# A change to a kernel

A Trainium2 kernel in raw Bass. Each change is traced through the code before it is run; then its result is given, and at the end why.

## The inputs

From the reference program:

~~~python
D_MODEL = 1024
BATCH = 1
SEQ = 256
DEPTH = 2
N_MIXERS = 2
N_REC_LAYERS = (DEPTH + 1) // 2
N_ATT_LAYERS = DEPTH // 2
EPS = 1e-6
D_RNN = D_MODEL
RG_BLOCKS = 4
RG_BW = D_RNN // RG_BLOCKS
CONV_W = 4
RG_C = 8.0
H_ATT = 16
D_QK = 64
D_V = 64
D_LAT = 128
H_IDX = 8
D_IDX = 64
TOPK_MAX = 256
Q_BLOCK = 128
ATT_SCALE = D_QK ** -0.5
IDX_W_SCALE = (H_IDX ** -0.5) * (D_IDX ** -0.5)
ATT_IN_SPLITS = [H_ATT * D_QK,
                 H_ATT * D_QK + D_LAT,
                 H_ATT * D_QK + D_LAT + H_IDX * D_IDX,
                 H_ATT * D_QK + D_LAT + H_IDX * D_IDX + D_IDX]
ATT_IN_DIM = ATT_IN_SPLITS[-1] + H_IDX
NUM_BUCKETS = 32
MAX_DISTANCE = 128
MAX_EXACT = NUM_BUCKETS // 2
D_FF = 4 * D_MODEL
DEPTH_2 = 1
GRID_W = 64
CTX_LEN = 256
D_BRANCH = D_MODEL // 2
NA_HEAD_DIM = 64
NA_HEADS = D_BRANCH // NA_HEAD_DIM
WIN_ROWS = 8
WIN_COLS = 16
Q_COLS = 16
BAND_COLS = min(Q_COLS + WIN_COLS, GRID_W)
SHORT_CONV_W = 3
CONF_CONV_W = 31
N_BRANCH = 3
NEG_INF = -1e30
def setup_inputs(seed=0):
    out = dict(first_inputs(seed))
    for name, value in second_inputs(seed + 1).items():
        if name != "x":
            out[name + "_2"] = value
    return out
def setup_inputs(seed=0):
    import zlib
    import numpy as np
    out = dict(_drawn_inputs(seed))
    spreads = {}
    factors = {'rec_b_a': 8.0,
     'rec_b_x': 8.0,
     'att_kv_norm_g': 7.488,
     'ctx_2': 2.742,
     'q_norm_g_2': 8.0,
     'k_norm_g_2': 8.0,
     'rpb_2': 52.912,
     'conv_conf_b_2': 8.0,
     'ln_conf_g_2': 5.851,
     'ln_conf_b_2': 25.811}
    for name, (base, spread) in spreads.items():
        noise = np.random.default_rng([zlib.crc32(name.encode()), seed]).standard_normal(out[name].shape)
        drawn = base * np.exp(spread * noise) if base else spread * noise
        out[name] = __import__('jax').numpy.asarray(drawn.astype(out[name].dtype))
    for name, factor in factors.items():
        out[name] = (out[name] * factor).astype(out[name].dtype)
    return out
~~~

## The kernel

This version passes the check below. Parts that the changes do not touch are left out, as marked.

~~~python
from contextlib import ExitStack
import numpy as np
import concourse.bass as bass
from concourse import mybir
F32, F32R = mybir.dt.float32, mybir.dt.float32r
ALU, AF, AX = mybir.AluOpType, mybir.ActivationFunctionType, mybir.AxisListType
NRAW, NW, NTT = 3, 4, 3
FIRST = (0, 2, 1, 3, 4, 6, 5, 7)
TN = [(t, n) for t in range(2) for n in range(2)]
def order():
    p = []
    xr = [(("xr", j), ("B", "rec_w_in", 0, 1024 + 256 * j)) for j in range(4)]
# ... lines 13 to 42 left out
def ada_order(l):
    return [(i, half, which) for i in range(4 if l else 8) for half in range(2) for which in range(1 if l else 2)]
def ada_prior(l, i, half, which):
    return (i - 1 + half, 1 - half, 0) if l else (i - 1, half, which)
# ... lines 47 to 52 left out
def columns():
    at = 0
# ... lines 55 to 69 left out
        self.kind, self.width, self.at = kind, WIDTH[kind], at
def chunks():
    out, i, m, at = {}, 0, 0, 0
    for key, piece in order():
# ... lines 74 to 81 left out
        self.sem, self.made, self.prior = sem, 0, prior
# ... lines 83 to 85 left out
    def at(self, *key):
        return self.sem, self.base + self.place[key]
    def made_so_far(self):
        return self.sem, self.base + self.made
    def tick(self, *key):
        self.made += 1
        assert self.place[key] == self.made, (key, self.made)
        assert self.prior is None or self.prior.made == len(self.prior.place), key
        return self.sem, 1
# ... lines 95 to 97 left out
    def wait_ge(self, sem, value):
        if self.seen.get(sem.name, 0) < value:
            self.e.wait_ge(sem, value)
            self.seen[sem.name] = value
class Memory:
    def __init__(self, nc, stack):
# ... lines 104 to 110 left out
        at = self.top
# ... lines 112 to 130 left out
        self.AD = self.tile("AD", [128, 2, 2048])
# ... lines 132 to 140 left out
        at = self.top
# ... lines 142 to 155 left out
        self.NB = self.tile("NB", [128, 2, 512])
        at = self.top
# ... lines 158 to 163 left out
        self.GT = self.tile("GT", [128, 1024])
# ... lines 165 to 176 left out
        self.J = self.tile("J", [128, 512])
        after = self.top
# ... lines 179 to 187 stand in the diff
        self.UU = self.tile("UU", [128, 4, 256])
# ... lines 189 to 192 left out
        self.CV2 = self.tile("CV2", [128, 2, 512])
        self.YB, self.YC = ([v[:, 4 * z:4 * z + 4, :] for v in self.XB] for z in range(2))
        self.banks = stack.enter_context(nc.psum_tensor("ps", [128, 8, 512], F32))
        self.PS = [self.banks[:, i, :] for i in range(8)]
# ... lines 197 to 200 left out
    def tile(self, name, shape, dt=F32):
        n = 4
        for d in shape[1:]:
            n *= d
        at, self.top = self.top, self.top + (n + 63) // 64 * 64
        self.highest = max(self.highest, self.top)
        assert self.top <= self.nc.sbuf_usable_end, name
        return self.nc.alloc_sbuf_tensor_at(name, shape, dt, offset=at)
    def stat(self, *key, n=1):
        if key not in self.stats:
# ... lines 211 to 218 left out
    def cc(self, name, i=0, n=1):
        return self.CP[:, self.C[name] + i:self.C[name] + i + n]
def two(tensor, j):
    return tensor[:, 2 * j:2 * j + 2, :].rearrange("p c s -> p (c s)")
def weights_of(M, c, col, n):
    return M.WH[:, c.s, col:col + n], M.WL[:, c.s, col:col + n]
def columns_matmul(T, M, S, key, x, bank, xready=None, parts=((0, 0), (0, 1), (1, 0), (1, 1))):
# ... lines 226 to 238 left out
def columns_wide(T, M, S, key, bank, second=None):
# ... lines 240 to 252 left out
def tokens_matmul(T, M, pairs, x, t, bank, n, first, last, col=0):
    xh, xl = x
    dst = M.PS[bank][:, col:col + n]
    for j, (c, at, k) in enumerate(pairs):
        h, l = weights_of(M, c, at, n)
        a, b = xh[:, k, t * 128:(t + 1) * 128], xl[:, k, t * 128:(t + 1) * 128]
        T.e.matmul(dst, a, h, start=first and j == 0, stop=False)
        T.e.matmul(dst, a, l, start=False, stop=False)
        made = T.e.matmul(dst, b, h, start=False, stop=last and j == len(pairs) - 1)
# ... lines 262 to 293 left out
def first_transposes(T, M, S, t):
    T.wait_ge(*S.ident.at())
    for n in range(2):
        T.wait_ge(*S.xn.at(0, t, n))
        for k in range(4 * n, 4 * n + 4):
            made = T.e.transpose(first_turned(M, k)[:, t * 128:(t + 1) * 128], M.XN[:, t, k * 128:(k + 1) * 128], M.cc("id", 0, 128))
        made.then_inc(*S.tr.tick(0, t, n))
def ada_rows(T, M, S, l, bank):
    n = 256 if l else 512
    T.wait_ge(*S.zeros.at("on"))
    T.wait_ge(*S.adacc.at(l, *ada_order(l)[-1]))
    for which in range(1 if l else 2):
        for q in range(4):
# ... lines 307 to 318 stand in the diff
        T.e.matmul(M.PS[3][:, 0:256], M.AR[:, 0, 0:128], M.AR[:, 0, 0:256], start=True, stop=True)
    T.wait_ge(*S.zeros.at("one"))
    T.wait_ge(S.grow, 16)
    for k in range(8):
        made = T.e.matmul(M.PS[1][:, 2 * k:2 * k + 2], M.GB[0:1, 0, k * 128:(k + 1) * 128], M.AR[0:1, 1, 0:2], start=True, stop=True)
    made.then_inc(*S.gcol.tick())
    T.e.matmul(M.PS[0][:, :], M.AR[:, 0, 0:128], M.AR[:, 0, :], start=True, stop=False).then_inc(*S.warm.tick())
# ... lines 326 to 348 left out
        made = columns_matmul(T, M, S, ("xr", j), M.XA, j) if j else first_piece()
        made.then_inc(*S.freed.tick("xr", j))
    def recurrence_gates(blk):
        T.wait_ge(S.ri_in[blk // 2], 16)
        for ch in (2 * blk, 2 * blk + 1):
            T.wait_ge(*S.conv.at(ch, 3))
# ... lines 355 to 396 left out
def up_by_tokens(T, M, S, l, j, t, halves=(0, 1)):
# ... lines 398 to 403 left out
        made = tokens_matmul(T, M, [(c, k * 256, k) for k in range(4 * a, 4 * a + 4)], M.XA, t, 4 + j, 256, a == 0, a == 1, t * 256)
# ... lines 405 to 416 left out
    up_by_tokens(T, M, S, l, 1, 0, halves=(0,))
    norm_transposes(T, M, S, k, 1)
    up_by_tokens(T, M, S, l, 1, 0, halves=(1,))
# ... lines 420 to 471 left out
DOTS = ((3, 5), (0, 4), (1, 2), (3, 5))
def tensor_dsa(T, M, S):
# ... lines 474 to 488 left out
    def key_weights(n):
        T.wait_ge(S.uk, 16)
        T.wait_ge(*S.res.at("mlp0", 1, n))
        for q in range(4):
            at = n * 512 + q * 128
            made = T.e.transpose(M.PS[2 + n][:, q * 128:(q + 1) * 128], M.UK[:, at:at + 128], M.cc("id", 0, 128))
# ... lines 495 to 499 left out
    T.wait_ge(*S.res.at("mlp0", 0, 0))
# ... lines 501 to 507 stand in the diff
        T.wait_ge(*S.xl.at(k, 1, t))
        T.e.transpose(M.PS[6 + t][:, 0:128], M.KC[:, t, 0:128], M.cc("id", 0, 128))
        T.e.transpose(M.PS[6 + t][:, 128:256], M.CN[:, t, :], M.cc("id", 0, 128)).then_inc(*S.kt.tick(t))
    def dots(m):
        banks = DOTS[m]
        T.wait_ge(*S.qiev.at(m // 2))
        for t in range(2):
# ... lines 515 to 521 stand in the diff
            for hp, b in zip((0, 64), banks):
                made = T.e.matmul(M.PS[b][:, a0:a1], M.QI[hp:hp + 64, m, q0:q0 + 128], M.KI[hp:hp + 64, 0:a1 - a0],
# ... lines 524 to 527 left out
    def keys(i):
        bank = (6, 7, 0, 4)[i]
# ... lines 530 to 541 left out
        made = columns_matmul(T, M, S, ("q", j), M.XA, (3, 0, 1, 2)[j], parts=parts)
# ... lines 543 to 547 left out
        for h2 in range(2):
# ... lines 549 to 552 left out
        for h2 in range(2):
# ... lines 554 to 565 left out
    def values(m):
# ... lines 567 to 572 left out
        at = 256 * (m % 2)
        for t, c0 in ((0, 0), (1, 128)):
# ... lines 575 to 578 left out
        made.then_inc(*S.pv.tick(m))
# ... lines 580 to 629 left out
def tensor_second(T, M, S):
    free = {b: S.res.at("mlp1", b // 2, b % 2) for b in range(4)}
    free[4], free[5], free[6], free[7] = S.up.at(1, 14), S.up.at(1, 14), S.up.at(1, 15), S.up.at(1, 15)
    def take(b):
        T.wait_ge(*free[b])
        return b
# ... lines 636 to 652 left out
    def head_turn(name, s, b):
# ... lines 654 to 659 left out
        free[b] = S.hev.at(name, s)
    def final_turn(t):
        for n in range(2):
            take(6 + n)
            T.wait_ge(*S.fxn.at(t, n))
            for q in range(4):
                at = n * 512 + q * 128
                made = T.e.transpose(M.PS[6 + n][:, q * 128:(q + 1) * 128], M.XN[:, t, at:at + 128], M.cc("id", 0, 128))
            made.then_inc(*S.ftr.tick(t, n))
# ... lines 669 to 678 stand in the diff
    free[2] = S.vev.at(2)
    head_turn("nk", 2, 4)
    final_turn(0)
    tokens("nv", M.XB, 3, 1, 3, cready)
    free[3] = S.vev.at(3)
# ... lines 684 to 686 left out
    free[0] = S.hnorm.at("nk", 0)
    tokens("nk", M.XA, 1, 1, 1, fready)
    free[1] = S.hnorm.at("nk", 1)
    tokens("nv", M.XA, 0, 0, 2, fready)
    free[2] = S.vev.at(0)
    head_turn("nk", 0, 4)
    tokens("nv", M.XA, 1, 1, 3, fready)
    free[3] = S.vev.at(1)
    head_turn("nk", 1, 5)
    tokens("nq", M.XA, 0, 0, 0, fready)
    free[0] = S.hnorm.at("nq", 0)
    tokens("nq", M.XA, 1, 1, 1, fready)
    free[1] = S.hnorm.at("nq", 1)
# ... lines 700 to 705 left out
        free[b] = S.zfree(key)
    def pair_logits(m, t):
        for h2 in range(2):
# ... lines 709 to 711 left out
        for h2 in range(2):
# ... lines 713 to 717 left out
        for h2 in range(2):
# ... lines 719 to 738 left out
        free[b] = S.yat.at(m)
# ... lines 740 to 775 left out
    def branch_gate(br, n):
        banks = []
# ... lines 778 to 781 left out
        for i in range(2):
# ... lines 783 to 790 left out
            tokens_matmul(T, M, pairs, M.XA, 1, banks[1], 512, i == 0, i == 1).then_inc(*S.freed.tick(*key))
# ... lines 792 to 806 left out
    def merged_turn(q):
        b = take(6 + q % 2)
        T.wait_ge(*S.merged.at(2, q))
        for c in range(4):
            made = T.e.transpose(M.PS[b][:, c * 128:(c + 1) * 128], two(M.MAC, q)[:, c * 128:(c + 1) * 128], M.cc("id", 0, 128))
        made.then_inc(*S.mtr.tick(q))
        free[b] = S.mtl.at(q)
# ... lines 814 to 816 left out
        T.wait_ge(*S.yal.at(k))
# ... lines 818 to 846 stand in the diff
        T.wait_ge(*S.cdiag.at(t))
    T.e.matmul(M.PS[4][:, 256:512], M.cc("ones", 0, 128), M.CV2[:, 0, 0:256], start=True, stop=True).then_inc(*S.crstd.tick())
# ... lines 849 to 872 left out
        made = last_block(j, 1)
# ... lines 874 to 895 left out
def high(A, M, S, *key, halves=(0, 1), whole=True):
# ... lines 897 to 902 left out
    for a in halves:
        sl = slice(a * h, (a + 1) * h)
        A.e.copy(M.WH[:, c.s, sl], M.RAW[:, c.r, sl]).then_inc(*S.hi.tick(key, a))
def square_sum(A, M, S, src, scale, *key):
    n = src.shape[-1]
    A.wait_ge(*S.ss.made_so_far())
    A.e.activation(M.J[:, 0:n], src, AF.Square, scale=scale, accum_out=M.stat("ss", *key)).then_inc(*S.ss.tick(*key))
# ... lines 910 to 925 left out
def norm_high(A, M, S, k, t, war=None):
# ... lines 927 to 932 left out
def scalar_rec(A, M, S, D):
# ... lines 934 to 957 left out
        for ch in (2 * j, 2 * j + 1):
            A.e.activation(M.XC[:, ch, :], M.XR[:, ch, 0:256], AF.Identity, scale=M.cc("cw", ch), bias=M.cc("cb", ch)).then_inc(*S.tap0.tick(ch))
    def decays(blk):
        A.wait_ge(*S.lam.at("hb"))
        for which in range(2):
# ... lines 963 to 965 left out
            for m in range(2):
                half_bias = M.lam2("HB")[:, 8 * which + 2 * blk + m:8 * which + 2 * blk + m + 1]
                A.e.activation(dst[:, blk, m * 256:(m + 1) * 256], M.PS[b][:, m * 256:(m + 1) * 256], AF.Tanh,
                               scale=0.5, bias=half_bias).then_inc(*S.sig.tick(blk, which, m))
        A.wait_ge(*S.lam.at("pc4"))
        for name, dst, func in (("NC4", M.AT, AF.Exp), ("PC4", M.SN, AF.Tanh)):
            for m in range(2):
                A.wait_ge(*S.sig.at(blk, 0, m))
                c4 = M.lam(name)[:, 2 * blk + m:2 * blk + m + 1]
                A.e.activation(dst[:, blk, m * 256:(m + 1) * 256], M.RT[:, blk, m * 256:(m + 1) * 256], func,
                               scale=c4, bias=c4).then_inc(*S.decay.tick(blk, name, m))
# ... lines 977 to 1074 left out
        made = A.e.activation(tile[:, q * 128:(q + 1) * 128], M.PS[bank][:, q * 128:(q + 1) * 128], AF.Identity,
                              bias=M.ADA[:, kk, which:which + 1], scale=M.AB[:, which, kk:kk + 1])
    made.then_inc(*count.tick(*key))
def scalar_dsa(A, M, S):
# ... lines 1079 to 1133 left out
    for t in range(2):
        A.wait_ge(*S.kt.at(t))
        A.e.copy(M.KI[:, t * 128:(t + 1) * 128], M.PS[6 + t][:, 0:128])
        A.e.copy(M.CT[:, t * 128:(t + 1) * 128], M.PS[6 + t][:, 128:256]).then_inc(*S.kiev.tick(t))
# ... lines 1138 to 1184 left out
def scalar_second(A, M, S):
# ... lines 1186 to 1199 left out
    def head_out(name, s, b):
# ... lines 1201 to 1208 left out
        A.e.activation(dst, src, AF.Copy, scale=gain).then_inc(*S.hev.tick(name, s))
    def value(s, b):
        A.wait_ge(*(S.tok.at("nv", s) if s != 1 else S.freed.at("nv", 1)))
        A.e.copy(M.VV[:, s, :], M.PS[b][:, :]).then_inc(*S.vev.tick(s))
    def final_shift(t):
        for n in range(2):
            A.wait_ge(*S.ftr.at(t, n))
            A.wait_ge(*S.ab.at(0))
            A.wait_ge(*S.tt_free("fin", t, n))
# ... lines 1218 to 1224 stand in the diff
    high(A, M, S, "nv", 1)
# ... lines 1226 to 1248 left out
    def half_tanh(*key):
        A.wait_ge(*(S.gate.at(key[1], key[2] // 2) if key[0] == "bgate" and key[2] % 2 == 0 else S.freed.at(*key)))
        A.wait_ge(*S.tt_free(*key))
        A.e.activation(M.TT[:, S.tt[key], :], M.PS[S.bank[key]][:, :], AF.Tanh, scale=0.5).then_inc(*S.half.tick(*key))
    def plain(scale, *key):
        A.wait_ge(*S.freed.at(*key))
        A.wait_ge(*S.tt_free(*key))
        A.e.activation(M.TT[:, S.tt[key], :], M.PS[S.bank[key]][:, :], AF.Copy, scale=scale).then_inc(*S.plain.tick(*key))
    def exps(m, t):
        for h2 in range(2):
            A.wait_ge(*S.nttr.at(m, t, h2))
            A.e.activation(M.LG2[:, h2, :], M.LG2[:, h2, :], AF.Exp, bias=M.stat("nnm", m, t, h2), scale=-1.0,
                           accum_out=M.stat("nsum", m, t, h2)).then_inc(*S.nex.tick(m, t, h2))
        for h2 in range(2):
            A.wait_ge(*S.nrec.at(m, t, h2))
            A.e.activation(M.LG2[:, h2, :], M.LG2[:, h2, :], AF.Copy, scale=M.stat("nrc", m, t, h2)).then_inc(*S.npn.tick(m, t, h2))
    def turned(m, t):
        for h2 in range(2):
# ... lines 1267 to 1274 stand in the diff
        A.wait_ge(*S.yat.at(m))
        A.e.copy(M.YA[0][:, m, :], M.TT[:, S.tt["ya", m], 0:256]).then_inc(*S.yah.tick(m))
    def conv_first(j):
        A.wait_ge(*S.glu.at(j))
        for ch in (2 * j, 2 * j + 1):
            A.e.activation(M.UU[:, ch, :], M.GLP[:, ch, 0:256], AF.Identity, scale=M.cc("fw", ch), bias=M.cc("fb", ch)).then_inc(*S.utap0.tick(ch))
    def short_first(j):
        A.wait_ge(*S.cvp.at(j))
        for ch in (2 * j, 2 * j + 1):
            A.e.activation(M.CVO[:, ch, :], M.CVP[:, ch, 0:256], AF.Copy, scale=M.cc("sw", ch)).then_inc(*S.stap0.tick(ch))
    def ys_high(j):
        A.wait_ge(*S.ys.at(j))
        A.wait_ge(*S.freed.at("nv", 1))
        A.e.copy(two(M.YB[0], j), two(M.CVO, j)).then_inc(*S.ysh.tick(j))
# ... lines 1289 to 1340 left out
    high(A, M, S, "bout", 1, 0)
    ys_high(1)
# ... lines 1343 to 1348 stand in the diff
        A.wait_ge(*S.tt_free("ct", j))
        A.e.activation(M.TT[:, S.tt["ct", j], :], two(M.UU, j), AF.Tanh, scale=0.5).then_inc(*S.ctz.tick(j))
    def conformer_high(j):
        A.wait_ge(*S.yc.at(j))
        A.e.copy(two(M.YC[0], j), two(M.UU, j)).then_inc(*S.ych.tick(j))
    def merged_high(q):
        A.wait_ge(*S.mtr.at(q))
        A.e.activation(M.MT[0][:, q // 2 * 4:q // 2 * 4 + 4, q % 2 * 128:(q % 2 + 1) * 128], M.PS[6 + q % 2][:, :].rearrange("p (c s) -> p c s", c=4),
                       AF.Copy, scale=0.5).then_inc(*S.mth.tick(q))
# ... lines 1358 to 1363 left out
    high(A, M, S, "bgate", 0, 0)
# ... lines 1365 to 1372 stand in the diff
    half_tanh("bgate", 0, 1)
# ... lines 1374 to 1421 left out
def mean_square(D, M, S, k, t):
    D.e.tensor_scalar(M.stat("var", k, t), M.stat("ss", k, t, 0), M.stat("ss", k, t, 1), 1e-6, ALU.add, ALU.add).then_inc(*S.var.tick(k, t))
# ... lines 1424 to 1429 left out
        D.e.scalar_tensor_tensor(out=M.XN[:, t, sl], in0=M.X[:, t, sl], scalar=M.stat("rstd", k, t), in1=M.GB[:, k % 2, sl],
                                 op0=ALU.mult, op1=ALU.mult).then_inc(*S.xn.tick(k, t, n))
# ... lines 1432 to 1437 left out
def residual(D, M, S, stage, last, t, n):
    D.wait_ge(*(S.freed.at(*last) if (t, n) == (1, 1) else S.acc.at(stage, t, n)))
    sl = slice(n * 512, (n + 1) * 512)
    D.e.tensor_tensor(M.X[:, t, sl], M.PS[2 * t + n][:, :], M.X[:, t, sl], ALU.add).then_inc(*S.res.tick(stage, t, n))
# ... lines 1442 to 1493 left out
    D.e.scalar_tensor_tensor(out=M.CS[:, 1, :], in0=M.CS[:, 0, :], scalar=1.0, in1=M.CP[:, M.C["c"]:M.C["c"] + 16],
                             op0=ALU.add, op1=ALU.mult).then_inc(*S.silu.tick())
# ... lines 1496 to 1498 left out
def vector_rec(D, M, S):
# ... lines 1500 to 1506 left out
        made = D.e.memset(M.EO[:, which, which:which + 1], 1.0)
# ... lines 1508 to 1527 left out
        D.e.scalar_tensor_tensor(out=M.XA[1][:, k, :], in0=first_turned(M, k), scalar=M.stat("gcol", n=16)[:, 2 * k:2 * k + 1],
                                 in1=M.XA[0][:, k, :].bitcast(F32), op0=ALU.mult, op1=ALU.subtract).then_inc(*S.xl.tick(0, k))
# ... lines 1530 to 1533 left out
    def taps(j):
        for k in range(1, 4):
            for ch in (2 * j, 2 * j + 1):
                D.wait_ge(*(S.tap0.at(ch) if k == 1 else S.conv.at(ch, k - 1)))
                D.e.scalar_tensor_tensor(out=M.XC[:, ch, :], in0=M.XR[:, ch, k:k + 256], scalar=M.cc("cw", 8 * k + ch),
                                         in1=M.XC[:, ch, :], op0=ALU.mult, op1=ALU.add).then_inc(*S.conv.tick(ch, k))
    def drive(blk):
# ... lines 1541 to 1544 left out
        D.e.scalar_tensor_tensor(out=M.SN[:, blk, :], in0=M.RT[:, blk, :], scalar=1.0, in1=M.SN[:, blk, :],
                                 op0=ALU.add, op1=ALU.mult).then_inc(*S.drive.tick(blk))
        D.e.scalar_tensor_tensor(out=M.IT[:, blk, :], in0=M.IT[:, blk, :], scalar=1.0, in1=two(M.XC, blk),
                                 op0=ALU.add, op1=ALU.mult).then_inc(*S.ix.tick(blk))
# ... lines 1549 to 1566 left out
    def scan(j):
        D.wait_ge(*S.forced.at(j))
        for m in range(2):
            at = slice(m * 256, (m + 1) * 256)
            D.e.tensor_tensor_scan(M.XR[:, 2 * j + m, 0:256], M.AT[:, j, at], M.IT[:, j, at], 0.0, ALU.mult, ALU.add).then_inc(*S.scan.tick(j, m))
# ... lines 1572 to 1597 left out
    gated_low(2)
    gated(3)
# ... lines 1600 to 1615 stand in the diff
        at = 2 * i + half
        D.wait_ge(S.aw[at % 3], 16 * (at // 3 + 1 + (len(range(at % 3, 16, 3)) if l else 0)))
        src = M.AWS[l][at % 3]
        k = 2 * i + half if l else i
# ... lines 1620 to 1632 stand in the diff
def modulated_split(D, M, S, tile, x, made, high_count, low_count, t, n):
    D.wait_ge(*made)
# ... lines 1635 to 1639 left out
def vector_mlp(D, M, S, l, stage, last):
    k = 1 + 2 * l
    def square(j):
        D.wait_ge(*S.relu.at(l, j))
        if j >= 2:
# ... lines 1645 to 1647 left out
            D.e.tensor_tensor(r, M.banks[:, b:b + 2, 0:256], r, ALU.add).then_inc(*S.up.tick(l, j))
# ... lines 1649 to 1651 left out
        D.e.scalar_tensor_tensor(out=M.SQ[:, j % 2, :], in0=M.RL[:, j % 2, :], scalar=0.0, in1=M.RL[:, j % 2, :],
                                 op0=ALU.max, op1=ALU.mult).then_inc(*S.sq.tick(l, j))
# ... lines 1654 to 1677 left out
    hidden_low(1)
    sums(1, 1)
# ... lines 1680 to 1685 stand in the diff
        if l and j in (7, 11):
            context_split(j // 4 - 1)
# ... lines 1688 to 1701 left out
def vector_dsa(D, M, S):
    residual_norm(D, M, S, "mlp0", ("down", 0, 15), 2, ("ckv", 0), ("ckv", 1), ("qi", 0))
    def latent_variance(t):
        D.wait_ge(*S.ss.at("kv", t))
        D.e.tensor_scalar(M.stat("var", "kv", t), M.stat("ss", "kv", t), 1.0 / 128, 1e-6, ALU.mult, ALU.add).then_inc(*S.var.tick("kv", t))
    def latent_norm(t):
        D.wait_ge(*S.rstd.at("kv", t))
        D.e.scalar_tensor_tensor(out=M.CN[:, t, :], in0=M.KC[:, t, 128:256], scalar=M.stat("rstd", "kv", t), in1=M.cc("gkv", 0, 128),
                                 op0=ALU.mult, op1=ALU.mult).then_inc(*S.cn.tick(t))
# ... lines 1711 to 1716 left out
    head_weights(1)
# ... lines 1718 to 1724 stand in the diff
        for t, (a0, a1) in enumerate(SPANS):
# ... lines 1726 to 1738 left out
    for t, (a0, a1) in enumerate(SPANS):
        D.wait_ge(*S.score.at(7, t))
        D.e.tensor_tensor(M.SCO[:, a1 - 128:a1], M.SCO[:, a1 - 128:a1], M.cc("cmask", 0, 128), ALU.add).then_inc(*S.top.tick("masked", t))
# ... lines 1742 to 1753 left out
    def logits(h):
# ... lines 1755 to 1758 left out
        for t, (a0, a1) in enumerate(SPANS):
            D.e.tensor_tensor_reduce(M.LG[:, h % 4, a0:a1], M.PS[4 + h % 2][:, a0:a1], M.BI[:, h % 4, a0:a1], -1.0, 3e38,
                                     ALU.add, ALU.min, M.stat("nm", h, t)).then_inc(*S.ttr.tick(h, t))
# ... lines 1762 to 1784 left out
def vector_second(D, M, S):
# ... lines 1786 to 1802 left out
    def head_sums(name, s):
        D.wait_ge(*S.hsq.at(name, s))
        v = M.stat("hv", name, s, n=8)
        D.e.tensor_reduce(v, M.TT[:, S.tt[name, s], :].rearrange("p (h d) -> p h d", h=8), AX.X, ALU.add).then_inc(*S.hsum.tick(name, s))
        D.wait_ge(*S.hsum.at(name, s))
        D.e.tensor_scalar(v, v, 1.0 / 64, 1e-6, ALU.mult, ALU.add).then_inc(*S.hvar.tick(name, s))
# ... lines 1809 to 1824 left out
    final_norm(1)
# ... lines 1826 to 1832 stand in the diff
    head_norm("nk", 2, 0)
    second_norm(1)
    head_sums("nk", 3)
    for i in range(2):
        D.e.memset(M.NB[:, i, 256:512], 0.0).then_inc(*S.nbz.tick(i))
    D.wait_ge(S.rest, 16)
    D.e.tensor_scalar(M.stat("qg"), M.cc("qg"), 0.125, None, ALU.mult).then_inc(*S.qgain.tick())
# ... lines 1840 to 1866 left out
    def taps(n):
        for ch, k in left[:n]:
            D.wait_ge(*(S.utap0.at(ch) if k == 1 else S.tap.at(ch, k - 1)))
            D.e.scalar_tensor_tensor(out=M.UU[:, ch, :], in0=M.GLP[:, ch, k:k + 256], scalar=M.cc("fw", 4 * k + ch),
                                     in1=M.UU[:, ch, :], op0=ALU.mult, op1=ALU.add).then_inc(*S.tap.tick(ch, k))
        del left[:n]
    def glu(j):
# ... lines 1874 to 1876 left out
        D.e.scalar_tensor_tensor(out=M.GLP[:, 2 * j:2 * j + 2, 15:271], in0=b, scalar=1.0, in1=a, op0=ALU.add, op1=ALU.mult).then_inc(*S.glu.tick(j))
    def silu_twice(dst, *key):
        D.wait_ge(*S.half.at(*key))
        D.e.scalar_tensor_tensor(out=dst, in0=M.TT[:, S.tt[key], :], scalar=1.0, in1=M.PS[S.bank[key]][:, :],
                                 op0=ALU.add, op1=ALU.mult).then_inc(*S.silu2.tick(*key))
    def pair(m, t):
        for h2 in range(2):
# ... lines 1884 to 1891 left out
        for h2 in range(2):
# ... lines 1893 to 1899 left out
        D.e.scalar_tensor_tensor(out=M.TT[:, S.tt["ya", m], 0:256], in0=M.PS[S.bank["pv", m]][:, 0:256], scalar=0.5,
                                 in1=M.AZ[:, m, :], op0=ALU.mult, op1=ALU.mult).then_inc(*S.yat.tick(m))
# ... lines 1902 to 1918 left out
        for ch in (2 * j, 2 * j + 1):
# ... lines 1920 to 1925 left out
        D.e.scalar_tensor_tensor(out=two(M.CVO, j), in0=two(M.CVO, j), scalar=0.5, in1=M.TT[:, S.tt["sz", j], :],
                                 op0=ALU.mult, op1=ALU.mult).then_inc(*S.ys.tick(j))
# ... lines 1928 to 1989 left out
    def gated(br, q):
# ... lines 1991 to 1994 left out
        if br == 1:
            if q == 0:
                D.wait_ge(*S.npv.at(3))
            D.e.scalar_tensor_tensor(out=two(M.MAC, q), in0=tile, scalar=1.0, in1=src, op0=ALU.add, op1=ALU.mult).then_inc(*S.gated.tick(br, q))
        else:
            D.e.scalar_tensor_tensor(out=tile, in0=tile, scalar=1.0, in1=src, op0=ALU.add, op1=ALU.mult).then_inc(*S.gated.tick(br, q))
    def merged(br, q):
        D.wait_ge(*S.gated.at(br, q))
        D.wait_ge(*(S.merged.at(0, q) if br == 2 else S.gated.at(1, q)))
        D.e.tensor_tensor(two(M.MAC, q), two(M.MAC, q), M.TT[:, S.tt["bgate", br, q], :], ALU.add).then_inc(*S.merged.tick(br, q))
    def centre():
        D.wait_ge(*S.mean.at())
# ... lines 2007 to 2009 left out
    def spread():
        D.wait_ge(*S.vari.at())
        D.e.tensor_scalar(M.stat("cve", n=2), M.PS[4][:, 256:260].rearrange("p (t o) -> p t o", o=2)[:, :, 0], 1e-6, None, ALU.add).then_inc(*S.cvar.tick())
# ... lines 2013 to 2015 left out
            D.e.tensor_scalar(M.CV2[:, 0, t * 128:(t + 1) * 128], M.cc("id", 0, 128), M.stat("crs", n=2)[:, t:t + 1], 512.0,
                              ALU.mult, ALU.mult).then_inc(*S.cdiag.tick(t))
    def layer_norm():
# ... lines 2019 to 2023 left out
        for j in range(2):
            D.wait_ge(*S.lnv.at(j))
            for ch in (2 * j, 2 * j + 1):
                D.e.tensor_scalar(M.UU[:, ch, :], M.UU[:, ch, :], M.cc("lg", ch), M.cc("lb", ch), ALU.mult, ALU.add).then_inc(*S.ln.tick(ch))
    def conformer_out():
        for j in range(2):
            D.wait_ge(*S.ctz.at(j))
            D.e.scalar_tensor_tensor(out=two(M.UU, j), in0=M.TT[:, S.tt["ct", j], :], scalar=1.0, in1=two(M.UU, j),
                                     op0=ALU.add, op1=ALU.mult).then_inc(*S.cu.tick(j))
        for j in range(2):
            D.wait_ge(*S.cu.at(j))
            D.wait_ge(*S.silu2.at("cz", j))
            D.e.scalar_tensor_tensor(out=two(M.UU, j), in0=two(M.UU, j), scalar=0.25, in1=two(M.AZ, j), op0=ALU.mult, op1=ALU.mult).then_inc(*S.yc.tick(j))
    def conformer_low():
        for j in range(2):
            D.wait_ge(*S.ych.at(j))
            D.e.tensor_tensor(two(M.YC[1], j), two(M.UU, j), two(M.YC[0], j).bitcast(F32), ALU.subtract).then_inc(*S.ycl.tick(j))
    def merged_low(q):
        D.wait_ge(*S.mth.at(q))
# ... lines 2043 to 2054 stand in the diff
    taps(4)
    gated(1, 0)
# ... lines 2057 to 2064 left out
    low(D, M, S, "bout", 0, 0)
    gated(1, 3)
# ... lines 2067 to 2072 stand in the diff
    merged(0, 0)
    merged(0, 1)
# ... lines 2075 to 2077 left out
    gated(0, 2)
    gated(0, 3)
# ... lines 2080 to 2085 stand in the diff
    spread_diagonal()
    low(D, M, S, "bgate", 2, 1)
    layer_norm()
    silu_twice(two(M.AZ, 1), "cz", 1)
# ... lines 2090 to 2112 left out
    for t, n in TN:
        D.wait_ge(*S.acc.at("w2", t, n))
        D.wait_ge(*S.gtev.at(n))
        D.wait_ge(*S.tt_free("o", t, n))
        for part, (at, w) in enumerate(out_parts(t, n)):
# ... lines 2118 to 2123 left out
            D.e.tensor_tensor(tile, src, M.GT[:, sl], ALU.mult).then_inc(*S.om.tick(t, n, part))
            D.wait_ge(*S.om.at(t, n, part))
            D.e.tensor_tensor(M.X[:, t, sl], M.X[:, t, sl], tile, ALU.add).then_inc(*S.ox.tick(t, n, part))
# ... lines 2127 to 2134 left out
def pool_program(P, M, S):
    P.e.memset(M.cc("id", 0, 128), 0.0).then_inc(*S.cleared.tick())
# ... lines 2137 to 2191 left out
def sync_program(Y, M, S, D):
# ... lines 2193 to 2202 left out
        at = M.CH["ri", half].at
# ... lines 2204 to 2235 left out
        for h2 in range(2):
# ... lines 2237 to 2252 left out
    at = M.ORDER.index(("q", 0))
    for key in M.ORDER[4:at]:
        if key == ("up", 0, 6):
            gain(2)
        for at in ADA_LOADS[0].get(key[2], ()) if key[:2] == ("up", 0) else ():
# ... lines 2258 to 2273 left out
    for key, heads in ((("wo", 0), ()), (("wo", 1), ()), (("wo", 2), (4, 5, 6, 7)), (("wo", 3), (8, 9, 10, 11)), (("up", 1, 0), (12, 13, 14, 15)),
                       (("up", 1, 1), ())):
# ... lines 2276 to 2278 left out
    for key in M.ORDER[M.ORDER.index(("up", 1, 2)):M.ORDER.index(("nk", 0))]:
        if key == ("up", 1, 3):
            gain(4)
        for at in ADA_LOADS[1].get(key[2], ()) if key[:2] == ("up", 1) else ():
            if at == 0:
                Y.wait_ge(*S.pv.at(7))
# ... lines 2285 to 2292 left out
    for key in M.ORDER[M.ORDER.index(("nk", 0)):]:
# ... lines 2294 to 2298 left out
        if key in grid_after:
# ... lines 2300 to 2302 left out
        for part, (at, w) in enumerate(out_parts(t, n)):
# ... lines 2304 to 2312 left out
        return self.pool if key in self.pool.place else self.vector
    def at(self, *key):
        return self.of(key).at(*key)
    def tick(self, *key):
        return self.of(key).tick(*key)
def signals(nc, stack, M):
    def count(name, keys):
        return Count(stack.enter_context(nc.semaphore("s_" + name)), [k if isinstance(k, tuple) else (k,) for k in keys])
    def then(prior, keys):
        return Count(prior.sem, [k if isinstance(k, tuple) else (k,) for k in keys], prior)
    def landed(name):
        return stack.enter_context(nc.semaphore("d_" + name))
    S = Signals()
    one = [()]
    S.xin = [landed(f"x{t}") for t in range(2)]
    S.raw = [landed(f"raw{r}") for r in range(NRAW)]
    S.g, S.bi = [landed(f"g{i}") for i in range(2)], [landed(f"bi{i}") for i in range(4)]
    S.aw = [landed(f"aw{i}") for i in range(3)]
    S.cx, S.nb = [landed(f"cx{t}") for t in range(2)], [landed(f"nb{i}") for i in range(2)]
    S.rest, S.uk, S.uv, S.out = (landed(n) for n in ("rest", "uk", "uv", "out"))
    S.grow, S.first, S.ri_in = landed("grow"), landed("first"), [landed(f"ri{i}") for i in range(2)]
    split = [(key, a) for key in M.SPLIT for a in range(2)]
    S.hi = count("hi", split)
    by_pool = [(key, a) for key, a in split if key in (("xr", 0), ("q", 2), ("q", 3))]
    S.lo = Lows(count("lo", [k for k in split if k not in by_pool]), count("lo_pool", by_pool))
    S.freed = count("freed", M.SPLIT)
    layers, blocks, heads = range(2), range(4), range(16)
    norms = [(k, t, n) for k in range(4) for t, n in TN]
    S.acc = count("acc", [(s, t, n) for s in ("rec", "mlp0", "dsa", "mlp1", "w2") for t, n in TN[:3]] + [("w2", 1, 1)])
# ... lines 2342 to 2348 stand in the diff
    S.kt = then(S.kv, range(2))
    S.dots = then(S.kt, blocks)
    S.ukt, S.kd, S.vd = count("keys_weights", range(2)), count("heads_keys", blocks), count("heads_values", [(1, 0), (1, 1), (0, 0), (0, 1)])
    S.lg, S.pt, S.pv = count("lg", range(8)), count("pt", heads), count("pv", range(8))
# ... lines 2353 to 2358 left out
    S.gate = count("gate", [(br, n) for br in (1, 0, 2) for n in range(2)])
    S.mtr = then(S.gate, blocks)
# ... lines 2361 to 2367 stand in the diff
    S.xrev, S.tap0 = count("xrev", blocks), count("tap0", range(8))
    S.sig = count("sig", [(blk, which, m) for blk in blocks for which in range(2) for m in range(2)])
    halves = [(blk, m) for blk in blocks for m in range(2)]
    S.decay = count("decays", [(blk, name, m) for blk in blocks for name in ("NC4", "PC4") for m in range(2)])
    S.sqrt = then(S.decay, blocks)
    S.gelu, S.ybh = (count(n, blocks) for n in ("gelu", "ybh"))
    S.arow = count("arow", layers)
    hidden = [(l, j) for l in layers for j in range(16)]
# ... lines 2376 to 2400 left out
    rows = [(k, t) for k in range(3) for t in range(2)]
# ... lines 2402 to 2405 left out
    S.silu = count("conditions", one)
    S.cm = then(S.silu, range(2))
    S.conv = count("conv", [(ch, k) for j in blocks for k in range(1, 4) for ch in (2 * j, 2 * j + 1)])
    S.drive, S.forced = count("drives", blocks), count("forced", blocks)
    S.ix, S.scan = count("ix", blocks), count("scan", halves)
# ... lines 2411 to 2417 stand in the diff
    S.top = then(S.score, [("masked", t) for t in range(2)] + [(w, r, t) for r in range(8) for w in ("top", "struck") for t in range(2)])
    S.mask = then(S.top, range(2))
# ... lines 2420 to 2422 left out
    S.qgain = count("constants", one)
    S.pads = then(S.qgain, one)
# ... lines 2425 to 2433 left out
    S.cvar = then(S.centred, one)
    S.cdiag = then(S.cvar, range(2))
    S.lnv = then(S.cdiag, range(2))
    S.ln = then(S.lnv, blocks)
    S.cu = then(S.ln, range(2))
# ... lines 2439 to 2445 stand in the diff
    S.ident = then(S.cleared, one)
    S.rstd = count("rstd", rows + [("kv", 0), ("kv", 1), (3, 0), (3, 1), ("ctx", 0), ("ctx", 1), ("fin", 0), ("fin", 1), ("mod", 0), ("mod", 1)])
    S.asq = count("asq", blocks)
    S.crs = then(S.asq, one)
    S.pn = count("pn", [(h, t) for h in heads for t in range(2)])
    S.hrstd = count("hrstd", by_head)
    turns = [("ga", 0), ("gb", 0), ("ga", 1), ("gb", 1), ("az", 0), ("az", 1), ("pv", 0), ("sc", 0), ("sv", 0), ("sc", 1), ("pv", 1),
             ("sv", 1), ("sb", 0), ("pv", 2), ("sz", 0), ("sb", 1), ("sz", 1), ("pv", 3)]
# ... lines 2454 to 2525 left out
def host_weights(i):
    parts = []
    for kind, name, layer, a in plan():
# ... lines 2529 to 2536 left out
        elif kind == "Q":
            if name == "w_in_2":
                k0, c0 = layer, a
# ... lines 2540 to 2550 left out
def host_constants(i):
# ... lines 2552 to 2562 left out
    sel = np.zeros((128, 8), np.float32)
# ... lines 2564 to 2589 left out
def host_biases(i):
# ... lines 2591 to 2595 left out
    c0 = np.clip(qc - 8, 0, 48)
# ... lines 2597 to 2625 left out
~~~

## The check

Each version is built for the chip and then run in the instruction-level simulator with its race detector on. The run must end, and the outputs must be finite and agree with the reference within bounds. A version can fail by a data race, a semaphore race, a deadlock, NaN or inf, wrong values, a read of memory that it has not written, or a refusal by the build. The simulator fills memory that was never written with NaN and refuses most reads of bytes that still belong to an earlier tile.

## Change 1, to the kernel above

~~~diff
--- before.py
+++ after.py
@@ -179,9 +179,10 @@
         self.CM = self.tile("CM", [128, 8, 2])
         self.EO = self.tile("EO", [128, 2, 32])
         self.AR = self.tile("AR", [128, 2, 512])
-        self.ADA = self.tile("ADA", [128, 24, 2])
+        self.ADA = self.tile("ADA", [128, 16, 2])
         self.CS = self.tile("CS", [128, 2, 16])
         self.AB = self.tile("AB", [128, 2, 8])
+        self.GR = self.tile("GR", [128, 256])
         self.PP = [self.P2[:, :, :], self.AR[:, :, :].rearrange("p a (k s) -> p (a k) s", k=2)]
         self.top = tmp
         self.GLP = self.tile("GLP", [128, 4, 286])
@@ -307,12 +308,12 @@
             made = T.e.matmul(M.PS[bank][32 * q:32 * q + 32, 0:n], M.EO[:, which, :], M.AD[:, which, q * n:(q + 1) * n],
                               start=which == 0, stop=l == 1 or which == 1)
     made.then_inc(*S.ada.tick("rows", l))
-def ada_columns(T, M, S, l, bank):
-    T.wait_ge(*S.arow.at(l))
+def ada_columns(T, M, S, bank):
+    T.wait_ge(*S.arow.at(0))
     T.wait_ge(S.rest, 16)
-    for m in range(2 if l else 4):
-        made = T.e.matmul(M.PS[bank][:, 8 * m:8 * m + 8], M.AR[:, l, m * 128:(m + 1) * 128], M.cc("sel", 0, 8), start=True, stop=True)
-    made.then_inc(*S.ada.tick("columns", l))
+    for m in range(4):
+        made = T.e.matmul(M.PS[bank][:, 8 * m:8 * m + 8], M.AR[:, 0, m * 128:(m + 1) * 128], M.cc("sel", 0, 8), start=True, stop=True)
+    made.then_inc(*S.ada.tick("columns", 0))
 def tensor_rec(T, M, S):
     T.wait_ge(*S.zeros.at("ar"))
     for i in range(2):
@@ -501,7 +502,7 @@
     ckv(1, 0)
     T.wait_ge(*S.res.at("mlp0", 0, 1))
     columns_matmul(T, M, S, ("qi", 0), M.XA, 1).then_inc(*S.freed.tick("qi", 0))
-    ada_columns(T, M, S, 0, 5)
+    ada_columns(T, M, S, 5)
     for t in range(2):
         T.wait_ge(*S.kc.at(t))
         T.wait_ge(*S.cn.at(t))
@@ -515,7 +516,7 @@
             T.wait_ge(*S.kiev.at(t))
         if m == 0:
             T.wait_ge(*S.uktev.at(1))
-            T.wait_ge(*S.adac.at(0))
+            T.wait_ge(*S.adac.at())
         elif m == 3:
             T.wait_ge(*S.rlh.at(1))
         for a0, a1, q0 in ((0, 128, 0), (128, 384, 128)):
@@ -669,10 +670,9 @@
             free[6 + n] = S.fev.at(t, n)
     take(6)
     ada_rows(T, M, S, 1, 6)
+    free[6] = S.arow.at(1)
     tokens("nk", M.XB, 2, 0, 0, cready)
     free[0] = S.hnorm.at("nk", 2)
-    ada_columns(T, M, S, 1, 6)
-    free[6] = S.adac.at(1)
     tokens("nk", M.XB, 3, 1, 1, cready)
     free[1] = S.hnorm.at("nk", 3)
     tokens("nv", M.XB, 2, 0, 2, cready)
@@ -818,29 +818,25 @@
     for n in range(2):
         branch_gate(1, n)
         branch(1, n, M.YB, short_ready)
-    for n in range(2):
-        take(6 + n)
-        for q in range(4):
-            T.wait_ge(*S.gdiag.at(n, q))
-        T.e.matmul(M.PS[6 + n][:, :], M.cc("ones", 0, 128), M.NB[:, n, :], start=True, stop=True).then_inc(*S.gt.tick(n))
-        free[6 + n] = S.gtev.at(n)
+    T.wait_ge(*S.arow.at(1))
+    for q in range(4):
+        take(4 + q)
+    for q in range(4):
+        row = slice(32 * q, 32 * q + 1)
+        made = T.e.matmul(M.PS[4 + q][:, 0:256], M.cc("ones", 0, 128)[row, :], M.GR[row, :], start=True, stop=True, tile_position=(32 * q, 0))
+    made.then_inc(*S.gt.tick())
+    for q in range(4):
+        free[4 + q] = S.gtev.at(q // 2)
     for n in range(2):
         branch_gate(0, n)
         branch(0, n, M.YA, attended)
     take(4)
-    for ch in range(4):
-        T.wait_ge(*S.tap.at(ch, 30))
-    for ch in range(4):
-        made = T.e.matmul(M.PS[4][:, 0:256], M.cc("ones", 0, 128), M.UU[:, ch, :], start=ch == 0, stop=ch == 3)
-    made.then_inc(*S.mean.tick())
+    T.wait_ge(*S.usum.at(1))
+    T.e.matmul(M.PS[4][:, 0:256], M.cc("ones", 0, 128), M.CV2[:, 1, 0:256], start=True, stop=True).then_inc(*S.mean.tick())
     z("cz", 0)
-    for j in range(2):
-        T.wait_ge(*S.csq.at(j))
+    T.wait_ge(*S.qsum.at(1))
     for t in range(2):
-        for ch in range(4):
-            at = (ch % 2) * 256 + t * 128
-            made = T.e.matmul(M.PS[4][:, 256 + 2 * t:258 + 2 * t], M.CV2[:, ch // 2, at:at + 128], M.cc("ones", 0, 2),
-                              start=ch == 0, stop=ch == 3)
+        made = T.e.matmul(M.PS[4][:, 256 + 2 * t:258 + 2 * t], M.CV2[:, 1, t * 128:(t + 1) * 128], M.cc("ones", 0, 2), start=True, stop=True)
     made.then_inc(*S.vari.tick())
     z("cz", 1)
     for t in range(2):
@@ -1218,7 +1214,7 @@
             modulate(A, M, S.fev, M.TT[:, S.tt["fin", t, n], :], 6 + n, n, 0, (t, n))
     squares(0)
     A.wait_ge(*S.ada.at("rows", 1))
-    A.e.copy(M.AR[:, 1, 0:256], M.PS[6][:, 0:256]).then_inc(*S.arow.tick(1))
+    A.e.copy(M.GR[:, :], M.PS[6][:, 0:256]).then_inc(*S.arow.tick(1))
     high(A, M, S, "nv", 0)
     squares(1)
     squares_again(0)
@@ -1267,8 +1263,6 @@
             A.wait_ge(*S.npt.at(m, t, h2))
             if m:
                 A.wait_ge(*S.npv.at(m - 1))
-            elif h2:
-                A.wait_ge(*S.adac.at(1))
             src = M.PS[6 + h2][:, :].rearrange("p (k q) -> p k q", k=4)
             A.e.copy(M.PP[h2][:, :, t * 128:(t + 1) * 128], src).then_inc(*S.npev.tick(m, t, h2))
     def ya_high(m):
@@ -1343,6 +1337,7 @@
     def conformer_squares():
         for j in range(2):
             A.wait_ge(*S.centred.at(j))
+            A.wait_ge(*S.mean.at())
             A.e.activation(M.CV2[:, j, :], two(M.UU, j), AF.Square).then_inc(*S.csq.tick(j))
     def conformer_tanh(j):
         A.wait_ge(*S.ln.at(2 * j + 1))
@@ -1365,8 +1360,9 @@
     half_tanh("bgate", 1, 3)
     high(A, M, S, "bgate", 0, 1)
     for n in range(2):
-        A.wait_ge(*S.gt.at(n))
-        A.e.activation(M.GT[:, n * 512:(n + 1) * 512], M.PS[6 + n][:, :], AF.Copy, scale=512.0).then_inc(*S.gtev.tick(n))
+        A.wait_ge(*S.gt.at())
+        A.e.activation(M.GT[:, n * 512:(n + 1) * 512].rearrange("p (b s) -> p b s", b=2), M.banks[:, 4 + 2 * n:6 + 2 * n, 0:256], AF.Copy,
+                       scale=512.0).then_inc(*S.gtev.tick(n))
     high(A, M, S, "bout", 0, 0)
     half_tanh("bgate", 0, 0)
     high(A, M, S, "bgate", 0, 2)
@@ -1600,16 +1596,18 @@
     low(D, M, S, "wout", 3)
     gated_low(3)
 def scales(D, M, S):
-    D.wait_ge(*S.adac.at(0))
+    D.wait_ge(*S.adac.at())
     for which in range(2):
         D.e.scalar_tensor_tensor(out=M.AB[:, which, :], in0=M.ADA[:, 8:16, which], scalar=1.0, in1=M.cc("g2", 0, 8),
                                  op0=ALU.add, op1=ALU.mult).then_inc(*S.ab.tick(which))
-def ada_out(D, M, S, l, bank):
-    D.wait_ge(*S.ada.at("columns", l))
-    c0, m = (16, 2) if l else (0, 4)
-    D.e.tensor_tensor(M.ADA[:, c0:c0 + 4 * m, :].rearrange("p (q m) w -> p m q w", m=m),
-                      M.PS[bank][:, 0:8 * m].rearrange("p (m q w) -> p m q w", m=m, w=2),
-                      M.cc("bada", 2 * c0, 8 * m).rearrange("p (q m w) -> p m q w", m=m, w=2), ALU.add).then_inc(*S.adac.tick(l))
+def ada_out(D, M, S, bank):
+    D.wait_ge(*S.ada.at("columns", 0))
+    D.e.tensor_tensor(M.ADA[:, :, :].rearrange("p (q m) w -> p m q w", m=4), M.PS[bank][:, 0:32].rearrange("p (m q w) -> p m q w", m=4, w=2),
+                      M.cc("bada", 0, 32).rearrange("p (q m w) -> p m q w", m=4, w=2), ALU.add).then_inc(*S.adac.tick())
+def gate_bias(D, M, S):
+    D.wait_ge(*S.pv.at(7))
+    for c in range(8):
+        D.e.tensor_scalar(M.AD[:, 0, c * 128:(c + 1) * 128], M.cc("id", 0, 128), M.cc("bada", 32 + 2 * c), None, ALU.mult).then_inc(*S.gbias.tick(c))
 def ada_sums(D, M, S, l, left, n):
     for key in left[:n]:
         i, half, which = key
@@ -1620,13 +1618,11 @@
         col = 0 if l else half * 1024
         dst = M.AD[:, which, col:col + 1024]
         scalar = M.CM[:, k, which:which + 1]
-        if k == 0:
+        if k == 0 and not l:
             D.wait_ge(*S.cm.at(which))
-            if l:
-                D.wait_ge(*S.pv.at(7))
             made = D.e.tensor_scalar(dst, src, scalar, None, ALU.mult)
         else:
-            D.wait_ge(*S.adacc.at(l, *ada_prior(l, *key)))
+            D.wait_ge(*(S.adacc.at(l, *ada_prior(l, *key)) if k else S.gbias.at(7)))
             made = D.e.scalar_tensor_tensor(out=dst, in0=src, scalar=scalar, in1=dst, op0=ALU.mult, op1=ALU.add)
         made.then_inc(*S.adacc.tick(l, *key))
     del left[:n]
@@ -1680,6 +1676,8 @@
     low(D, M, S, "down", l, 1)
     for j in range(2, 16):
         square(j)
+        if l and j == 2:
+            gate_bias(D, M, S)
         sums(j, 0)
         if l and j in (5, 9):
             context_scaled(j // 4 - 1)
@@ -1718,7 +1716,7 @@
     low(D, M, S, "qi", 1, halves=(0,))
     latent_norm(1)
     low(D, M, S, "qi", 1, halves=(1,))
-    ada_out(D, M, S, 0, 5)
+    ada_out(D, M, S, 5)
     scales(D, M, S)
     def score(h):
         D.wait_ge(*S.rlh.at(h))
@@ -1826,7 +1824,6 @@
     variance(D, M, S, "mod", 0)
     low(D, M, S, "nv", 1, halves=(0,))
     second_norm(0)
-    ada_out(D, M, S, 1, 6)
     head_sums("nk", 2)
     low(D, M, S, "nv", 1, halves=(1,))
     variance(D, M, S, "mod", 1)
@@ -2043,12 +2040,18 @@
         h, l = [v[:, q // 2 * 4:q // 2 * 4 + 4, q % 2 * 128:(q % 2 + 1) * 128] for v in M.MT]
         D.e.scalar_tensor_tensor(out=l, in0=M.PS[6 + q % 2][:, :].rearrange("p (c s) -> p c s", c=4), scalar=0.5, in1=h.bitcast(F32),
                                  op0=ALU.mult, op1=ALU.subtract).then_inc(*S.mtl.tick(q))
-    def gate_diagonal(n):
-        for q in range(4):
-            D.e.tensor_scalar(M.NB[:, n, q * 128:(q + 1) * 128], M.cc("id", 0, 128), M.ADA[:, 16 + 4 * n + q, 0:1], None,
-                              ALU.mult).then_inc(*S.gdiag.tick(n, q))
-    gate_diagonal(0)
-    gate_diagonal(1)
+    def channel_sums():
+        for ch in range(4):
+            D.wait_ge(*S.tap.at(ch, 30))
+        D.e.tensor_tensor(M.CV2[:, 0, :], two(M.UU, 0), two(M.UU, 1), ALU.add).then_inc(*S.usum.tick(0))
+        D.wait_ge(*S.usum.at(0))
+        D.e.tensor_tensor(M.CV2[:, 1, 0:256], M.CV2[:, 0, 0:256], M.CV2[:, 0, 256:512], ALU.add).then_inc(*S.usum.tick(1))
+    def square_sums():
+        for j in range(2):
+            D.wait_ge(*S.csq.at(j))
+        D.e.tensor_tensor(M.CV2[:, 0, :], M.CV2[:, 0, :], M.CV2[:, 1, :], ALU.add).then_inc(*S.qsum.tick(0))
+        D.wait_ge(*S.qsum.at(0))
+        D.e.tensor_tensor(M.CV2[:, 1, 0:256], M.CV2[:, 0, 0:256], M.CV2[:, 0, 256:512], ALU.add).then_inc(*S.qsum.tick(1))
     low(D, M, S, "bgate", 1, 2)
     taps(3)
     low(D, M, S, "bgate", 1, 3)
@@ -2067,6 +2070,7 @@
     taps(9)
     low(D, M, S, "bgate", 0, 2)
     taps(len(left))
+    channel_sums()
     low(D, M, S, "bgate", 0, 3)
     gated(0, 0)
     gated(0, 1)
@@ -2080,6 +2084,7 @@
     centre()
     merged(0, 2)
     merged(0, 3)
+    square_sums()
     low(D, M, S, "bgate", 2, 0)
     spread()
     silu_twice(two(M.AZ, 0), "cz", 0)
@@ -2342,7 +2347,7 @@
     S.tr, S.gcol = count("tr", norms), count("gcol", one)
     S.warm = then(S.gcol, one)
     S.ri = count("ri", [(blk, which) for blk in blocks for which in range(2)])
-    S.ada = count("ada", [(what, l) for l in layers for what in ("rows", "columns")])
+    S.ada = count("ada", [("rows", 0), ("columns", 0), ("rows", 1)])
     S.turn = count("turn", [(l, j) for l in layers for j in range(2)])
     S.ctr, S.ftr = count("ctr", TN), count("ftr", TN)
     S.kv = count("latents", one)
@@ -2361,7 +2366,7 @@
     S.mean = count("sums", one)
     S.vari = then(S.mean, one)
     S.crstd = then(S.vari, one)
-    S.gt = count("gt", range(2))
+    S.gt = count("gt", one)
     S.ss = count("ss", norms[:1] + norms[2:12] + [("kv", 0), ("kv", 1)] + norms[12:] + [(s, t, n) for s in ("ctx", "fin", "mod") for t, n in TN])
     by_block = [(0, k) for k in FIRST] + norms[4:]
     S.xh, S.ctanh, S.lamexp = count("xh", by_block), count("ctanh", one), count("lamexp", one)
@@ -2411,7 +2416,7 @@
     S.y, S.ybl, S.otl = (count(n, blocks) for n in ("y", "ybl", "otl"))
     S.res = count("res", [(s, t, n) for s in ("rec", "mlp0", "dsa", "mlp1") for t, n in TN])
     S.sq, S.htl = count("sq", hidden), count("htl", hidden)
-    S.adacc, S.adac, S.ab = count("adacc", [(l, *key) for l in layers for key in ada_order(l)]), count("adac", layers), count("ab", range(2))
+    S.adacc, S.adac, S.ab = count("adacc", [(l, *key) for l in layers for key in ada_order(l)]), count("adac", one), count("ab", range(2))
     S.cxn, S.cxh, S.cxl, S.x1, S.fxn, S.fxh, S.fxl = (count(n, TN) for n in ("cxn", "cxh", "cxl", "x1", "fxn", "fxh", "fxl"))
     S.cn, S.wi, S.nbz = (count(n, range(2)) for n in ("cn", "wi", "nbz"))
     S.score = count("score", [(h, t) for h in range(8) for t in range(2)])
@@ -2439,7 +2444,9 @@
     S.yc = then(S.cu, range(2))
     S.ycl = then(S.yc, range(2))
     S.mtl = then(S.ycl, blocks)
-    S.gdiag = count("gdiag", [(n, q) for n in range(2) for q in range(4)])
+    S.gbias = count("gbias", range(8))
+    S.usum = then(S.gbias, range(2))
+    S.qsum = then(S.usum, range(2))
     parts = [(t, n, part) for t, n in TN for part in range(len(out_parts(t, n)))]
     S.om, S.ox = count("om", parts), count("ox", parts)
     S.cleared = count("identity", one)
~~~

### Trace

1. Hunks in order.
- Memory: `ADA` shrinks to [128,16,2] and `GR` [128,256] is added.
- `ada_columns` keeps layer 0 only. `adac` becomes a single count.
- Bank 6 is now freed by `arow.at(1)`.
- The gate broadcast becomes four one-row matmuls from `GR` into banks 4 to 7, with one `gt` tick.
- The mean and variance matmuls read pre-summed `CV2[:, 1, 0:256]` after `usum(1)` and `qsum(1)`.
- Scalar writes `GR` instead of `AR[:, 1]`, loses an `adac.at(1)` wait in `turned`, gains a `mean` wait in `conformer_squares`, and copies GT from two banks at a time.
- Vector gains `gate_bias`, `channel_sums` and `square_sums`. It loses `ada_out(..., 1, 6)` and `gate_diagonal`.
- Counts `ada`, `gt`, `adac`, `gbias`, `usum` and `qsum` are redefined.

2. Space. `ADA` goes from 192 to 128 bytes and `GR` adds 1024, a net 960 bytes per partition. The tile sits beside `AR`, above `after`, and `AR` is already live together with `GLP` through `PP`. The total cannot be formed because the sizes of many tiles are left out.

3. Is the bias placed in the right columns? Old mapping for layer 1: ADA index 16 + 2q + m received AR column m*128+p of row q, plus `bada` at 2*(16+2q+m). New mapping: `gate_bias` writes `AD[:, 0, c*128:(c+1)*128] = id * bada[32+2c]`. With c = 2q+m the column is q*256 + m*128 + p and the bias is at 32+2c. For c=0 that is 32, for c=3 it is 38, for c=7 it is 46. `ada_rows` sums over partitions, so the diagonal yields one bias value per column. The values agree.

4. Does the accumulation start correctly? For l=1, k=0 the instruction is now in0*scalar + dst, with a wait on `gbias.at(7)`. All eight increments must have arrived for that value. For k=1, `ada_prior` gives (0,0,0), and for k=7 it gives (3,0,0), as before. The lost `cm` wait is covered, since layer 0 waited for both `cm` values on this same queue. The lost `pv.at(7)` wait now stands at the head of `gate_bias`.

5. Is `gate_bias` issued before the first layer 1 sum? It stands before `sums(2, 0)`. A `sums(1, 1)` comes earlier, and its body is left out. The layer 1 weight loads are issued by a loop that starts at `("up", 1, 2)`, which suggests no layer 1 sum is taken at j=1. `ADA_LOADS` is not printed either, so a small doubt remains. The `bada` operand has landed: Vector waited for the `columns` tick, and TensorE gave it after `S.rest`.

6. `GR` write and read. `ada_rows` with n=256 writes all four quadrants of `PS[6][:, 0:256]`, and column 0 of `EO[:, 0, :]` is the one set to 1.0, so sums lie on partitions 0, 32, 64, 96. Scalar copies all 128 partitions to `GR` and ticks `arow(1)`. TensorE waits on `arow.at(1)` before reading `GR[row, :]`. Bank 6 is next taken by `final_turn(0)`, which waits for the same tick, so the matmul cannot meet the copy.

7. Are the one-row matmuls legal? Both operands start at partition 32q, K=1, output is 128 by 256 fp32, 1 KiB in one bank. Position (32q, 0) matches the operand and output starts, as the Trainium skill's "TensorE: Matmul & The Clock Gate" page demands; rows 0, 32, 64, 96 are allowed there. Could different row tiles collide? The "PSUM — Partial Sum Buffer" page makes unordered writes from two row tiles of one tiling mode into one bank and quadrant an error. Here each q has its own bank, 4+q. One `made.then_inc` on the last suffices, because matmuls complete in program order.

8. GT values. `ones` is 1/512 in effect, since the mean over 512 channels uses it and the copies multiply by 512. Bank 4+2n+b holds row q=2n+b, landing in GT columns n*512 + b*256, which is q*256. Scalar may read a 3-D PSUM pattern across two banks. `free[4+q]` is `gtev.at(q // 2)`, matching which copy reads which bank.

9. Can `take(4)` and `take(5)` hang? Scalar performs the GT copies before `high(A, M, S, "bout", 0, 0)`. Vector does `low(..., "bout", 0, 0)` and then `gated(1, 3)`. If bank 4 or 5 were freed by `gated(1, 3)`, TensorE would wait for Vector, Vector for Scalar's high part, and Scalar for `gt`. If they are gate banks freed by `half_tanh("bgate", 1, 3)`, that stands before the GT copies and closes. The bank choices of `branch_gate` and `branch` are left out. This is the main open place, but no printed line makes the cycle.

10. Removed waits in `turned`. `adac.at(1)` protected the last read of `AR[:, 1]` by `ada_columns` for layer 1. That read and its write are both gone. `AR[:, 0]` was last read by a TensorE matmul far earlier; Scalar waits on `npt`, a later matmul-queue increment, so the write of `PP[1]` follows it.

11. Mean. `channel_sums` waits for tap 30 of four channels, adds UU 0,1 to UU 2,3 into `CV2[:, 0, :]`, waits `usum(0)`, and adds the halves into `CV2[:, 1, 0:256]`. The sum covers all four channels for each token. TensorE waits `usum(1)`. Scalar overwrites `CV2` only after `mean`, which closes the write after read for j=1; the read of `CV2[:, 0]` by Vector is ordered through `usum(1)` and `mean`.

12. Variance. Vector waits both `csq`, sums in place, waits `qsum(0)`, then writes `CV2[:, 1, 0:256]`. TensorE waits `qsum(1)`; outputs at columns 256:258 and 258:260 are each a single started matmul, and clearing bits leaves data. `spread_diagonal` writes `CV2[:, 0]` after `vari`, which follows `qsum(1)`. Does `square_sums` before `low("bgate", 2, 0)` close a cycle? It needs `csq`, then `centred`, which `centre()` above it supplies. The hidden Scalar order around it does not show a reverse need.

13. Counts. `gbias` 1 to 8, `usum` 9 to 10, `qsum` 11 to 12 on one semaphore, all ticked by Vector in that program order, satisfying the `prior` assertion. `ada` ticks run rows 0, columns 0, rows 1, in TensorE's order. `adac` has one key and both readers use `at()`.

14. Weighing. No printed line gives a race or a wrong value. The riskiest access is the use of banks 4 and 5 for the gate broadcast. Its data hazard closes with `take(4 + q)`, while a hang depends on unseen bank numbers. The `GR` read closes with `T.wait_ge(*S.arow.at(1))`. The forecast is a pass, with deadlock as the main alternative.

Verdict before the run: it passes the check (chance of passing: 71 in 100).

### Result

The version passed the check.

## Why change 1 passed

A near version failed with a data race:

~~~text
PsumBankConflict: PSUM bank conflict (core 0): PE WRITE(ps) and the earlier PE WRITE(ps) both use PSUM bank 6, partitions 0-31, and nothing orders them: the earlier instruction is PE instruction #4300 and engine PE is only synchronized with PE instructions through #4227. PSUM collision: two Tensor Engine matmuls from different row tiles (stationary operands at SBUF partitions 0 and 32, tiling mode 32x128) write the same PSUM bank quadrant (partitions 0-127 and 0-127) without ordering. The PE array runs different row tiles of one tiling mode concurrently; on trn2 this is NRT error 1004 (PSUM_COLLISION) at 4 or more fp32 columns per matmul and silently wrong sums at 1-2 columns.
[cut]
~~~

From that version to this one:

~~~diff
--- before.py
+++ after.py
@@ -820,13 +820,12 @@
         branch(1, n, M.YB, short_ready)
     T.wait_ge(*S.arow.at(1))
-    for n in range(2):
-        take(6 + n)
-    for q in (0, 2, 1, 3):
+    for q in range(4):
+        take(4 + q)
+    for q in range(4):
         row = slice(32 * q, 32 * q + 1)
-        made = T.e.matmul(M.PS[6 + q // 2][:, q % 2 * 256:(q % 2 + 1) * 256], M.cc("ones", 0, 128)[row, :], M.GR[row, :], start=True, stop=True,
-                          tile_position=(32 * q, 0))
+        made = T.e.matmul(M.PS[4 + q][:, 0:256], M.cc("ones", 0, 128)[row, :], M.GR[row, :], start=True, stop=True, tile_position=(32 * q, 0))
     made.then_inc(*S.gt.tick())
-    for n in range(2):
-        free[6 + n] = S.gtev.at(n)
+    for q in range(4):
+        free[4 + q] = S.gtev.at(q // 2)
     for n in range(2):
         branch_gate(0, n)
@@ -1363,5 +1362,6 @@
     for n in range(2):
         A.wait_ge(*S.gt.at())
-        A.e.activation(M.GT[:, n * 512:(n + 1) * 512], M.PS[6 + n][:, :], AF.Copy, scale=512.0).then_inc(*S.gtev.tick(n))
+        A.e.activation(M.GT[:, n * 512:(n + 1) * 512].rearrange("p (b s) -> p b s", b=2), M.banks[:, 4 + 2 * n:6 + 2 * n, 0:256], AF.Copy,
+                       scale=512.0).then_inc(*S.gtev.tick(n))
     high(A, M, S, "bout", 0, 0)
     half_tanh("bgate", 0, 0)
~~~

The easiest place to break is the gate broadcast: four one-row matmuls whose operands start at partitions 0, 32, 64 and 96, so they run in four different row tiles. Each writes all 128 output partitions.

The near version put them at `M.PS[6 + q // 2][:, q % 2 * 256:(q % 2 + 1) * 256]`, so q=0 and q=1 shared bank 6, and q=2 and q=3 shared bank 7. The message names bank 6 and stationary operands at partitions 0 and 32, which likely are q=0 and q=1. Their columns, 0:256 and 256:512, do not overlap. The order `(0, 2, 1, 3)` only put another row tile's matmul between them, and the message says that the earlier write is #4300, while PE was synchronized with its own instructions only through #4227.

The deciding rule is in the message and in the Trainium skill's PSUM page, which agree: two row tiles of one tiling mode may not write one bank and quadrant unordered.

The passing version writes `M.PS[4 + q][:, 0:256]`, one bank per row tile, so no pair remains. `take(4 + q)` guards each bank's earlier users. The copy reads `M.banks[:, 4 + 2 * n:6 + 2 * n, 0:256]`, banks 4,5 and then 6,7, and `free[4 + q] = S.gtev.at(q // 2)` matches. The chip was not run.

The trace in hindsight. Step 7 decided it: it asked whether different row tiles could collide and closed that with one bank per q, the very rule the near version broke. Step 9 left the bank numbers of `branch_gate` and `branch` open, and with them a possible cycle through banks 4 and 5; the pass settles that no such cycle exists in this build. Step 5 rested on left-out lines for whether `sums(1, 1)` takes a layer 1 sum before `gate_bias`; the pass speaks against it. Step 12 left the hidden Scalar order around `csq` open, and the run ended, so nothing hangs there. Step 2 formed no total, and the build accepted the space.

To carry over. When matmuls are moved to operands at different 32-partition starts, check that no two row tiles of one tiling mode write the same PSUM bank and quadrant without ordering, even at disjoint columns or with another matmul issued between them.
